# A change to a kernel

A Trainium2 kernel in Tile. Each change is traced through the code before it is run; then its result is given, and at the end why.

## The inputs

From the reference program:

~~~python
D_MODEL = 1024
BATCH = 1
SEQ = 512
DEPTH = 1
DEC_BATCH = 1
DEC_SEQ = 1024
PAST_LEN = 128
GRID_W = 64
D_CONV = 256
CONV_K = 31
D_POOL = 256
POOL_WINDOWS = (2, 4, 8, 16)
N_POOL_GROUPS = len(POOL_WINDOWS)
POOL_GROUP = D_POOL // N_POOL_GROUPS
D_SC = 256
SC_K = 3
N_HEADS = 4
HEAD_DIM = 64
D_ATT = N_HEADS * HEAD_DIM
WIN_ROWS = 8
WIN_COLS = 16
Q_BLOCK_COLS = 16
KEY_BLOCK_COLS = 32
N_BRANCH = 4
D_FF = 2816
FFN_K = 3
EPS = 1e-6
NEG_INF = -1e30
OFF_A = 0
OFF_B = OFF_A + 2 * D_CONV
OFF_C = OFF_B + D_POOL
OFF_D = OFF_C + 3 * D_SC
OFF_G = OFF_D + 3 * D_ATT
D_IN = OFF_G + N_BRANCH * D_MODEL
kernel_name = 'hybrid_gated_parallel_encoder'
_drawn_inputs = setup_inputs
def setup_inputs(seed: int = 0) -> dict:
    key = jax.random.key(seed)
    ks = jax.random.split(key, 24)
    f32 = jnp.float32
    def nrm(k, shape, s):
        return jax.random.normal(k, shape, f32) * s
    L = DEPTH
    return {
        'x_prompt': nrm(ks[0], (BATCH, SEQ, D_MODEL), 1.0),
        'x_sample': nrm(ks[1], (DEC_BATCH, DEC_SEQ, D_MODEL), 1.0),
        'norm1_g': 1.0 + nrm(ks[2], (L, D_MODEL), 0.05),
        'w_in': nrm(ks[3], (L, D_MODEL, D_IN), D_MODEL ** -0.5),
        'b_gate': nrm(ks[4], (L, N_BRANCH, D_MODEL), 0.1),
        'conv_a_w': nrm(ks[5], (L, CONV_K, D_CONV), CONV_K ** -0.5),
        'conv_a_b': nrm(ks[6], (L, D_CONV), 0.02),
        'ln_a_g': 1.0 + nrm(ks[7], (L, D_CONV), 0.05),
        'ln_a_b': nrm(ks[8], (L, D_CONV), 0.02),
        'w_out_a': nrm(ks[9], (L, D_CONV, D_MODEL), D_CONV ** -0.5),
        'pool_w': nrm(ks[10], (L, N_POOL_GROUPS, POOL_GROUP, POOL_GROUP), POOL_GROUP ** -0.5),
        'pool_scale': 1.0 + nrm(ks[11], (L, D_POOL), 0.1),
        'w_out_b': nrm(ks[12], (L, D_POOL, D_MODEL), D_POOL ** -0.5),
        'sc_w': nrm(ks[13], (L, SC_K, D_SC), SC_K ** -0.5),
        'w_out_c': nrm(ks[14], (L, D_SC, D_MODEL), D_SC ** -0.5),
        'rpb': nrm(ks[15], (L, N_HEADS, 2 * WIN_ROWS - 1, 2 * WIN_COLS - 1), 0.1),
        'w_out_d': nrm(ks[16], (L, D_ATT, D_MODEL), D_ATT ** -0.5),
        'w_o': nrm(ks[17], (L, D_MODEL, D_MODEL), D_MODEL ** -0.5),
        'norm2_g': 1.0 + nrm(ks[18], (L, D_MODEL), 0.05),
        'w_up': nrm(ks[19], (L, D_MODEL, 2 * D_FF), D_MODEL ** -0.5),
        'ffn_conv_w': nrm(ks[20], (L, FFN_K, 2 * D_FF), FFN_K ** -0.5),
        'w_down': nrm(ks[21], (L, D_FF, D_MODEL), D_FF ** -0.5),
        'final_g': 1.0 + nrm(ks[22], (D_MODEL,), 0.05),
    }
def setup_inputs(seed=0):
    import zlib
    import numpy as np
    out = dict(_drawn_inputs(seed))
    spreads = {}
    factors = {'conv_a_b': 5.028, 'ln_a_g': 3.304, 'ln_a_b': 8.0, 'rpb': 8.0}
    for name, (base, spread) in spreads.items():
        noise = np.random.default_rng([zlib.crc32(name.encode()), seed]).standard_normal(out[name].shape)
        drawn = base * np.exp(spread * noise) if base else spread * noise
        out[name] = jnp.asarray(drawn.astype(out[name].dtype))
    for name, factor in factors.items():
        out[name] = (out[name] * factor).astype(out[name].dtype)
    return out
~~~

## The kernel

This version passes the check below. Parts that the changes do not touch are left out, as marked.

~~~python
from contextlib import ExitStack
import itertools
import numpy as np
import concourse.bacc as bacc
import concourse.bass as bass
import concourse.tile as tile
from concourse import mybir
from concourse.bass_utils import run_bass_kernel_spmd
F32 = mybir.dt.float32
F32R = mybir.dt.float32r
I32 = mybir.dt.int32
AF = mybir.ActivationFunctionType
ALU = mybir.AluOpType
PSUM = bass.MemoryType.PSUM
P = 128
DM = 1024
SEQ_P, SEQ_S = 512, 1024
T = SEQ_P + SEQ_S
C = 512
NC = T // C
KT = DM // P
GW = 64
# ... lines 23 to 27 left out
WINDOWS = (2, 4, 8, 16)
HD = 64
PADW = 1584
OFF = (16, 544, 1056)
# ... lines 32 to 39 stand in the diff
LATE = ("T1", "B22", "T4")
IN_HL2 = [("T3", k) for k in range(4)]
NORM_D = 1
SC_AT = 4
ST = 3
EARLY = 5
PC = {}
_n = 0
for _name, _w in (
    ("g1", 8), ("g2", 8), ("gf", 8), ("bg", 32), ("cw", 62), ("cb", 2), ("lg", 2), ("lb", 2),
    ("ps", 2), ("sc", 6), ("fc", 132), ("iw", 2), ("ec", 32), ("cm", 128), ("rm", 24),
# ... lines 51 to 54 left out
NPAR = _n
def encoder(ctx, tc, xT, w_in, w_out, w_o, w_up, w_dn, par, rrel, outT):
    nc = tc.nc
    V, S, G, PE, SP = nc.vector, nc.scalar, nc.gpsimd, nc.tensor, nc.sync
    def dram(name, shape, dt=F32):
        return tc.dram_tile(shape, dt, name=name)
    def pool(stack, name, bufs, **kw):
        if name in ("cpool", "small"):
            return stack.enter_context(tc.tile_pool(name=name, bufs=bufs, **kw))
        return stack.enter_context(tc.tile_pool(name=name, bufs=bufs, reuse_waits="tile", **kw))
    gate_d = [dram(f"gate_d{d}", [P, NC, 4, C]) for d in range(8)]
    x2_d = [dram(f"x2_d{d}", [P, T]) for d in range(8)]
    f_d = [dram(f"f_d{j}", [P, T]) for j in range(NJ)]
# ... lines 68 to 74 stand in the diff
    cpool = pool(ctx, "cpool", 1)
    small = pool(ctx, "small", 3)
    NG = PC["gf"]
    pg = cpool.tile([P, NG], F32, name="pg")
    SP.dma_start(pg, par[:, :NG])
    pt = cpool.tile([P, NPAR - NG], F32, name="pt")
    ones = cpool.tile([P, P], F32, name="ones")
    V.memset(ones, 1.0)
    def pcols(name, a=0, n=1, rows=slice(None)):
        o = PC[name] + a
        return pg[rows, o : o + n] if o < NG else pt[rows, o - NG : o - NG + n]
    def pc(name, i=0):
        return pcols(name, i)
    ident = pcols("id", 0, P)
    def cols(k):
        return slice(k * P, (k + 1) * P)
    def ch(c):
        return slice(c * C, (c + 1) * C)
    def split(hi, lo, src):
        S.copy(hi, src)
        V.tensor_tensor(lo, src, hi.bitcast(F32), ALU.subtract)
    def split_scaled(hi, lo, src, scale):
        S.activation(hi, src, AF.Copy, scale=scale)
        V.scalar_tensor_tensor(lo, src, scale, hi.bitcast(F32), ALU.mult, ALU.subtract)
    def mm3(ps, w, ws, x, first, last, chain=False):
        kw = {"skip_group_check": True} if chain else {}
        PE.matmul(ps, w[0][:, ws], x[0], start=first, stop=False, **kw)
        PE.matmul(ps, w[0][:, ws], x[1], start=False, stop=False, **kw)
        PE.matmul(ps, w[1][:, ws], x[0], start=False, stop=last, **kw)
    def rsqrt(v, n):
# ... lines 105 to 108 left out
        for _ in range(3):
            V.scalar_tensor_tensor(t, y, -0.5, y, ALU.mult, ALU.mult)
            V.tensor_tensor(t, t, v, ALU.mult)
            V.scalar_tensor_tensor(y, t, 1.5, y, ALU.add, ALU.mult)
        return y
    def rms_scale(dg, ps, srcs, n_mean, n=C):
        nb = n // P
        for b in range(nb):
            for k, s in enumerate(srcs):
                PE.matmul(ps[:, b : b + 1], s[:, cols(b)], ones[:, 0:1], start=(k == 0), stop=(k == len(srcs) - 1))
        with tc.high_priority():
            v = small.tile([P, 4], F32, tag="rs_v", name="rs_v")[:, :nb]
            V.tensor_scalar(v, ps[:, 0:nb], 1.0 / n_mean, EPS, ALU.mult, ALU.add)
            y = rsqrt(v, nb)
            V.tensor_tensor(
                dg[:, :n].rearrange("p (a b) -> p a b", b=P),
                ident[:, None, :].broadcast_to([P, nb, P]),
# ... lines 126 to 131 stand in the diff
        rms_scale(dg, ps, srcs, n_mean, n)
        spread(dg, ps, n)
    wp = pool(ctx, "wp", 2)
    wdn, ff = {}, {}
    def wd_tiles(j, p):
        return [[p.tile([P, DM], F32R, tag=f"w{x}", name=f"wd{x}{j}") for x in ("hi", "lo")]]
    def load_wd(j, tiles):
        raw = wp.tile([P, DM], F32, tag="wraw", name=f"wdr{j}")
        SP.dma_start(raw, w_dn[j])
        wdn[j] = []
        for a, (hi, lo) in enumerate(tiles):
            n = DM // len(tiles)
            split(hi, lo, raw[:, a * n : (a + 1) * n])
# ... lines 145 to 154 left out
    with ExitStack() as outer:
        hlp = pool(outer, "hlp", 48)
        def hl(name):
            return hlp.tile([P, C], F32R, tag="hl", name=name)
        def load_w(src, nm, scale=None, cuts=()):
            raw = wp.tile([P, DM], F32, tag="wraw", name=f"wr_{nm}")
            whi = wp.tile([P, DM], F32R, tag="whi", name=f"wh_{nm}")
# ... lines 162 to 187 left out
        ops, pr = {}, {}
        class PairWeights:
            def __init__(self, nm, src, st):
                self.q, self.nm, self.src, self.st = {}, nm, src, st
            def prepare(self, j):
                for part in self.parts(j):
                    part()
            def parts(self, j):
                a, nm = {}, self.nm
                for n, src in zip("12", self.src(j)):
                    raw = wp.tile([P, DM], F32, tag="wraw", name=f"wr_{nm}{n}{j}")
                    SP.dma_start(raw, src)
                    a[n + "1"], a[n + "2"] = raw[:, :C], raw[:, C:]
                w = self.q[j] = {}
                def plain(n):
                    w[n] = hl(f"A{nm}{n}h{j}"), hl(f"A{nm}{n}l{j}")
                    split(*w[n], a[n])
                def combo(n, tag, x, y, op):
                    t = self.st(f"S{nm}{n}_{j}")
                    G.tensor_tensor(t, x, y, op)
                    return t
                def mixed(n, tag, t):
                    o = wp.tile([P, DM], F32R, tag=tag, name=f"S{nm}{n}s{j}")
                    w[n] = o[:, :C], o[:, C:]
                    split(*w[n], t)
                def rest():
                    sums()
                    plain("21")
                    plain("22")
                def sums():
                    s1 = combo("1", "whi", a["21"], a["22"], ALU.add)
                    s2 = combo("2", "whi", s1, a["11"], ALU.subtract)
                    mixed("2", "whi", s2)
                    s3 = combo("3", "wlo", a["11"], a["21"], ALU.subtract)
                    mixed("3", "wlo", s3)
                    mixed("1", "whi", s1)
                    s4 = combo("4", "wlo", a["12"], s2, ALU.subtract)
                    mixed("4", "wlo", s4)
                return [lambda: plain("11"), lambda: plain("12"), rest]
# ... lines 227 to 229 left out
        def open_zps(n):
            ups_stack.close()
            zps[0] = pool(ups_stack, f"zps{n}", n, space=PSUM)
        def ztile(name):
            return zps[0].tile([P, C], F32, tag="z", name=name)
        open_zps(8)
        def prompt(j, n, wq=wq):
            z = ztile(f"pp{wq.nm}{n}{j}")
            for k in range(KT):
                mm3(z, wq.q[j][f"{n}{1 + k // 4}"], cols(k % 4), pr[k], k == 0, k == KT - 1)
            return z
        def product(z, w, xn, first=True, chain=False):
            for k in range(4):
                mm3(z, w, cols(k), ops[xn, k], first and k == 0, k == 3, chain)
            return z
        h = [[None] * KT for _ in range(NC)]
        def gate_idx(i, d):
            return 18 + 8 * i + d
        gates = [(i, d) for d in range(8) for i in range(4)]
        def perm(x):
            return x.rearrange("p (j r c) -> p r j c", j=4, r=8)
# ... lines 251 to 264 stand in the diff
            def load_x(k, c):
                x[k, c] = tt(f"x{k}_{c}")
                SP.dma_start(x[k, c], xT[k * P : (k + 1) * P, ch(c)])
            raw0 = {}
            def x0(*ks):
                for k in ks:
                    load_x(k, 0)
                    raw0[k] = hl(f"rh{k}"), hl(f"rl{k}")
                    split_scaled(*raw0[k], x[k, 0], pc("g1", k))
            first = [load_w(w_in[12], "q0", HD**-0.5, (P, C)), load_w(w_in[14], "k0", None, (P, C))]
# ... lines 275 to 281 left out
                    x0(1)
            x0(2)
            for n in range(2):
                first[n][1](2)
# ... lines 286 to 296 stand in the diff
                for a in range(2):
                    w = tt(f"m{n}h{a}", F32R), tt(f"m{n}l{a}", F32R)
                    s = raw[:, a * C : (a + 1) * C]
# ... lines 300 to 305 stand in the diff
                if n in (0, 2):
# ... lines 307 to 328 stand in the diff
                split(*h[c][k], x[k, c])
            def qk_out(n, p, c, z):
                if c == 0:
                    t = go(f"{n}r{p}")
                    V.tensor_tensor(t, z, rbp, ALU.mult)
                    z = t
                hi, lo = go(f"{n}sh{p}{c}", F32R), go(f"{n}sl{p}{c}", F32R)
                if n == "q":
                    zz = z.rearrange("p (r j c) -> p r j c", r=8, j=4)
                    S.copy(perm(hi), zz)
                    V.tensor_tensor(perm(lo), zz, perm(hi).bitcast(F32), ALU.subtract)
                else:
                    split(hi, lo, z)
                for t, m in ((hi, "h"), (lo, "l")):
                    SP.dma_start(qk_d[n, p, m][:, ch(c)], t.bitcast(F32))
            z0 = {0: ztile("zt00"), 2: ztile("zt02")}
            for k in range(KT):
# ... lines 346 to 402 stand in the diff
                        SP.dma_start(
# ... lines 404 to 409 stand in the diff
                G.tensor_tensor(t3, b22, b12, ALU.subtract)
                V.tensor_tensor(b12, b12, b11, ALU.subtract)
                V.tensor_tensor(b22, b22, b12, ALU.subtract)
                G.tensor_tensor(b21, b21, b22, ALU.subtract)
                for n, src in (("T1", b12), ("T2", b22), ("T3", t3), ("T4", b21)):
                    hi, lo = tt(f"{n}h{k}", F32R), tt(f"{n}l{k}", F32R)
# ... lines 416 to 448 stand in the diff
                    nonlocal credit
                    credit = min(credit + gain, gain + 1.0)
                    while bg and credit >= 1.0:
                        bg.pop(0)()
                        credit -= 1.0
                plan = []
                def ftile(idx, evac):
                    plan.append((idx, evac))
                def then(fn):
                    plan.append(fn)
# ... lines 459 to 471 stand in the diff
                            ]
                        vv = ap.tile([P, 3, 2 * P], F32R, tag="vv", name=f"vv{nm}")
                        SP.dma_start(
                            vv[:, :nt].bitcast(F32),
                            vt_d[j, k0 // GW : k0 // GW + nk, :, p * 2 * P : (p + 1) * 2 * P].rearrange(
# ... lines 477 to 481 left out
                        for hh in range(2):
                            rows = slice(hh * HD, (hh + 1) * HD)
# ... lines 484 to 510 left out
                            S.activation(sv, sv, AF.Copy, scale=ri)
                            tp = mps.tile([P, C], F32, tag="m", name=f"tp{nm}{hh}")
                            for i in range(nt):
                                PE.transpose(tp[:, cols(i)], s[:, cols(i)], ident)
                            tv = tp[:, :n].rearrange("p (t q) -> p t q", q=P)
                            split(ph[:, :nt, hh, :], pl[:, :nt, hh, :], tv)
                        o = sps.tile([P, C], F32, tag="s", name=f"o{nm}")
                        ov = o[:, 0:256]
                        for i in range(nt):
                            a, b = (x[:, i].rearrange("p a b -> p (a b)") for x in (ph, pl))
                            PE.matmul(ov, vv[:, i, :P], a, start=(i == 0), stop=False)
                            PE.matmul(ov, vv[:, i, :P], b, start=False, stop=False)
# ... lines 523 to 542 stand in the diff
                        for j in range(4):
                            then(lambda kd=kd, j=j: bg.append(lambda: step(*kd, j)))
                def conv_branch(i):
                    sig = {}
                    def ev_g(c, z):
                        sig[c] = go(f"sig{i}{c}")
                        S.activation(sig[c], z, AF.Sigmoid)
# ... lines 550 to 561 stand in the diff
                    ftile(4 + i, ev)
                    def sums():
                        xb, s1, s2 = t["xb"], big(f"pa{i}"), big(f"pb{i}")
                        a, b = 9, 1575
                        V.tensor_tensor(s1[:, a:b], xb[:, a - 1 : b - 1], xb[:, a:b], ALU.add)
                        src, dst = s1, s2
                        for lev in range(1, 4 if i else 2):
                            st = 1 << (lev - 1)
                            a, b = a + st, b - st
                            rows = slice(0, P) if (i and lev < 3) else slice(HD, P)
                            V.tensor_tensor(
                                dst[rows, a:b], src[rows, a - st : b - st], src[rows, a + st : b + st], ALU.add
                            )
                            src, dst = dst, src
                        s_lo, s_hi = dst, src
                        halves = ((s_lo, slice(0, HD)), (s_hi, slice(HD, P)))
                        for c0, e0 in ((OFF[0], 0), (OFF[1], 0), (OFF[0] + C - 8, 8), (HI - 8, 8)):
                            for s, rows in halves:
                                e = pcols("ec", i * 16 + e0, 8, rows)
                                V.tensor_tensor(s[rows, c0 : c0 + 8], s[rows, c0 : c0 + 8], e, ALU.mult)
                        for s, rows in halves:
                            V.scalar_tensor_tensor(
                                s_lo[rows, LO:HI], s[rows, LO:HI], pcols("iw", i, 1, rows), xb[rows, LO:HI],
                                ALU.mult, ALU.subtract,
                            )
                        pw = pcols("pw", i * P, P)
# ... lines 588 to 603 stand in the diff
                    def conv():
                        pr = t["pr"]
                        cc = t["cc"] = big(f"cc{i}")
                        a = cc[:, LO:HI]
                        S.activation(a, pr[:, LO:HI], AF.Copy, scale=pc("sc", i * 3 + 1))
                        V.scalar_tensor_tensor(a, pr[:, LO - 1 : HI - 1], pc("sc", i * 3), a, ALU.mult, ALU.add)
                        V.scalar_tensor_tensor(a, pr[:, LO + 1 : HI + 1], pc("sc", i * 3 + 2), a, ALU.mult, ALU.add)
# ... lines 611 to 667 stand in the diff
                    glu, acc[i] = (cvp.tile([P, PADW], F32, tag="cv", name=f"{n}{i}") for n in ("glu", "acc"))
                    pads(glu, 16)
                    for c in range(NC):
                        SP.dma_start(glu[:, OFF[c] : OFF[c] + C], glu_d[i][:, ch(c)])
                    a = acc[i][:, LO:HI]
                    yield
                    for k in range(CONV_K):
                        g = glu[:, LO + k - 15 : HI + k - 15]
                        w = pc("cw", i * CONV_K + k)
# ... lines 677 to 683 stand in the diff
                acc[0] = cvp.tile([P, PADW], F32, tag="cv", name="accn0")
                SP.dma_start(acc[0][:, LO:HI], acc_d)
                yield
                t = {}
                def center(c):
                    cs = slice(OFF[c], OFF[c] + C)
                    mu = ztile(f"mu{c}")
                    for i in range(2):
                        PE.matmul(mu, ones, acc[i][:, cs], start=(i == 0), stop=(i == 1))
                    sq = []
                    for i in range(2):
                        V.scalar_tensor_tensor(
                            acc[i][:, cs], mu, -1.0 / 256, acc[i][:, cs], ALU.mult, ALU.add
                        )
                        q = go(f"lsq{c}{i}")
                        S.activation(q, acc[i][:, cs], AF.Square)
                        sq.append(q)
                    G.tensor_tensor(sq[0], sq[0], sq[1], ALU.add)
                    t[c] = sq[0]
                def scale(c):
                    rb = ztile(f"rbl{c}")
                    dg = go(f"dgl{c}")
                    rms_scale(dg, rb, [t[c]], 256)
                    t[c] = dg, rb
                def apply(c):
                    spread(*t[c])
                    for i in range(2):
# ... lines 711 to 719 stand in the diff
                ):
                    fn(c)
                    yield
            step = side()
            bs = {}
# ... lines 725 to 733 stand in the diff
                y, wz, xz = (ztile(f"{m}g{n}") for m in "ywx")
                product(y, w["11"], "B11", True, True)
                a = go(f"ga{n}")
                S.copy(a, y)
                if not end:
                    wg.prepare(n + 1)
                def plain(s, gate):
                    z = prompt(n, s, wg)
                    gate_out(*gate, 0, z, go(f"gp{s}{n}"))
# ... lines 743 to 776 left out
                product(wz, w["22"], "T4", False, True)
                V.tensor_tensor(u2, wz, u2, ALU.add)
# ... lines 779 to 781 left out
                gate_out(*ga, 2, y, go(f"gr{n}"))
                tick(TAPS - 5)
            for _ in step:
# ... lines 785 to 797 stand in the diff
                        SP.dma_start(g, gate_d[d][:, c])
                        for i in range(4):
                            z = ztile(f"y{d}{c}{i}")
                            for k in range(2):
                                mm3(z, w, cols(i * 2 + k), bs[i, k, c], k == 0, k == 1)
                            V.tensor_tensor(g[:, i], z, g[:, i], ALU.mult)
                        G.tensor_tensor(g[:, 0], g[:, 0], g[:, 1], ALU.add)
                        G.tensor_tensor(g[:, 2], g[:, 2], g[:, 3], ALU.add)
                        V.tensor_tensor(merged[d][:, ch(c)], g[:, 0], g[:, 2], ALU.add)
                    w0, w1 = rest.next(), rest.next()
                    merged += [big(f"m{d}") for d in range(2)]
                    for c in range(NC):
# ... lines 810 to 822 left out
                accs = [rb0, xt("nacc1"), xt("nacc2")]
# ... lines 824 to 851 left out
                def norm2(c):
                    ps, dg = ztile(f"rb2_{c}"), xt(f"dg2_{c}")
# ... lines 854 to 868 left out
                    return hl2p.tile([P, C], F32R, tag="hl", name=name)
# ... lines 870 to 927 left out
        def load_late():
            for n in LATE:
                for k in range(4):
                    t = et(f"late{n}{k}")
                    SP.dma_start(body(t), late_d[n, k])
                    ops[n, k] = tuple(hl3p.tile([P, C], F32R, tag="hl", name=f"{n}{x}{k}") for x in "hl")
                    split(*ops[n, k], body(t))
        for j in range(NJ):
# ... lines 936 to 940 left out
            def scaled(n, z):
# ... lines 942 to 948 left out
            def add(name, z, y):
# ... lines 950 to 957 left out
            def conv(r, f):
# ... lines 959 to 970 left out
            p1 = prod("11", "B11")
# ... lines 972 to 1012 left out
        ys = [ytile(f"yp0{d}") for d in range(8)]
# ... lines 1014 to 1016 left out
    with ExitStack() as p4:
# ... lines 1018 to 1032 left out
        def finish(c, ys, x3, x3p2, t0, n, on_pool):
# ... lines 1034 to 1042 left out
            def norm():
                rb = ytile(f"rb4_{c}{t0}")
                rms_bcast(acc, rb, [acc], DM, n)
                rs = dn.tile([P, C], F32, tag="acc4", name=f"rs4{c}{t0}", bufs=2)
                S.copy(rs[:, :n], rb[:, :n])
                final = c == NC - 1 and t0 > 0
                for d in range(8):
                    x = x3[d][:, ts]
                    if d in on_pool:
                        S.activation(x, x, AF.Copy, scale=pc("gf", d))
                        G.tensor_tensor(x, x, rs[:, :n], ALU.mult)
                    else:
                        V.scalar_tensor_tensor(x, x, pc("gf", d), (rb if final else rs)[:, :n], ALU.mult, ALU.mult)
                    if d % 2:
                        o = outT[(d - 1) * P : (d + 1) * P, c * C + t0 : c * C + t0 + n]
                        SP.dma_start(o.rearrange("(a p) t -> p a t", p=P), x3p2[d // 2][:, :, ts])
            return evac, norm
        for c in range(NC):
            if c:
                fetch(c, 0)
                fetch(c, 1)
                ys = [ytile(f"yp{c}{d}") for d in range(7)]
# ... lines 1065 to 1087 left out
            if c == NC - 1:
# ... lines 1089 to 1091 left out
                ys = [ytile(f"yq{d}") for d in range(8)]
# ... lines 1093 to 1104 left out
def _constants():
    ec = np.ones((P, 2, 16), np.float32)
    iw = np.ones((P, 2), np.float32)
    for g, w in enumerate(WINDOWS):
        rows, i = slice((g % 2) * 64, (g % 2) * 64 + 64), g // 2
        iw[rows, i] = 1.0 / w
        for t in range(8):
            ec[rows, i, t] = w / (min(t, w // 2) + w // 2)
            right = 7 - t
# ... lines 1114 to 1132 left out
def kernel(**inp):
# ... lines 1134 to 1153 left out
    par = np.concatenate([parts[k] for k in PC], 1)
# ... lines 1155 to 1177 left out
~~~

## The check

Each version is built for the chip and then run in the instruction-level simulator with its race detector on. The run must end, and the outputs must be finite and agree with the reference within bounds. A version can fail by a data race, a semaphore race, a deadlock, NaN or inf, wrong values, a read of memory that it has not written, or a refusal by the build. The simulator fills memory that was never written with NaN and refuses most reads of bytes that still belong to an earlier tile. Tile gives a tile its slot at its first write; tiles of one tag take their slots in the order in which the code first writes them, while other ready work may be reordered; a deadlock over slots is found when the kernel is built.

## Change 1, to the kernel above

~~~diff
--- before.py
+++ after.py
@@ -32,8 +32,8 @@
 LO, HI = 16, 1568
 CB = (0, 8, 24, 32)
 RL = 520
-STEPS = 0.7
-TAPS = 6
+STEPS = 0.95
+TAPS = 5
 TPA = 40
 TPN = 34
 NBIG = 9
@@ -68,7 +68,7 @@
     qk_d = {(n, p, x): dram(f"{n}{x}_d{p}", [P, T]) for n in "qk" for p in range(2) for x in "hl"}
     vt_d = dram("vt_d", [4, T // GW, 32, 4 * P])
     t_d = {(n, k): dram(f"t_d{n}{k}", [2, P, C]) for n in ("T1", "T2", "T3", "T4") for k in range(4)}
-    bs_d = {(i, k, c): dram(f"bs_d{i}{k}{c}", [2, P, C]) for i in range(4) for k in range(2) for c in range(NC)}
+    bs_d = {(i, k, c): dram(f"bs_d{i}{k}{c}", [P, C]) for i in range(4) for k in range(2) for c in range(NC)}
     glu_d = [dram(f"glu_d{i}", [P, T]) for i in range(2)]
     acc_d = dram("acc_d", [P, HI - LO])
     late_d = {(n, k): dram(f"late_d{n}{k}", [P, C]) for n in LATE for k in range(4)}
@@ -126,6 +126,7 @@
                 y[:, :, None].broadcast_to([P, nb, P]),
                 ALU.mult,
             )
+        return y
     def spread(dg, ps, n=C):
         PE.matmul(ps[:, :n], ones, dg[:, :n], start=True, stop=True)
     def rms_bcast(dg, ps, srcs, n_mean, n=C):
@@ -251,14 +252,15 @@
         def pads(x, w):
             for a, b in ((LO - w, LO), (OFF[0] + C, OFF[1]), (HI, HI + w)):
                 G.memset(x[:, a:b], 0.0)
-        def spill(i, k, c, hi, lo):
-            for t, m in ((hi, 0), (lo, 1)):
-                SP.dma_start(bs_d[i, k, c][m], t.bitcast(F32))
+        pairs = [(gates[2 * n], gates[2 * n + 1]) for n in range(16)]
+        def keep(ins):
+            return tc.keep_in_program_order(ins)
+        tp = None
+        def tt(name, dt=F32):
+            return tp.tile([P, C], dt, tag="t", name=name)
         with ExitStack() as pha:
             tp = pool(pha, "tp", TPA)
             go1 = pool(pha, "go1", 8)
-            def tt(name, dt=F32):
-                return tp.tile([P, C], dt, tag="t", name=name)
             def go(name, dt=F32):
                 return go1.tile([P, C], dt, tag="go", name=name)
             x = {}
@@ -286,11 +288,8 @@
                 if n == 0:
                     x0(3)
             x0(4, 5, 6, 7)
-            SP.dma_start(pt, par[:, NG:])
-            for k in range(KT):
-                load_x(k, 1)
             more = []
-            for n, (idx, scale) in enumerate(((13, HD**-0.5), (15, None))):
+            def more_w(n, idx, scale):
                 raw = wp.tile([P, DM], F32, tag="wraw", name=f"wr_m{n}")
                 SP.dma_start(raw, w_in[idx])
                 halves = []
@@ -300,6 +299,33 @@
                     split(*w, s) if scale is None else split_scaled(*w, s, scale)
                     halves.append(w)
                 more.append(halves)
+            stat, sq = {}, {}
+            def square(k, c):
+                q = tt(f"sq0_{c}{k}")
+                S.activation(q, x[k, c], AF.Square)
+                if k in (0, 4):
+                    sq[c, k] = q
+                else:
+                    a = sq[c, k & 4]
+                    (V if c == 1 and k > 4 else G).tensor_tensor(a, a, q, ALU.add)
+            more_w(0, 13, HD**-0.5)
+            for k in range(4):
+                load_x(k, 1)
+            more_w(1, 15, None)
+            SP.dma_start(pt, par[:, NG:])
+            for k in range(4, KT):
+                load_x(k, 1)
+            for k in range(KT):
+                square(k, 1)
+            vw = [[tt(f"vw{m}{a}", F32R) for a in range(4)] for m in "hl"]
+            for t in range(2):
+                raw = wp.tile([P, DM], F32, tag="wraw", name=f"wr_v{t}")
+                SP.dma_start(raw, w_in[16 + t])
+                for a in range(4):
+                    hi, lo = (vw[m][a].rearrange("p (k t d) -> p k t d", k=2, t=2)[:, :, t, :] for m in range(2))
+                    split(hi, lo, raw[:, a * 256 : (a + 1) * 256].rearrange("p (k d) -> p k d", k=2))
+            for k in range(KT):
+                square(k, 0)
             for k in range(KT):
                 load_x(k, 2)
             def quad_w(n, k):
@@ -307,22 +333,11 @@
                     return first[n // 2][0], cols(k)
                 return more[n // 2][k // 4], cols(k % 4)
             QUAD = (("q", 0), ("q", 1), ("k", 0), ("k", 1))
-            stat = {}
-            def stats(c):
-                accs = []
-                for k in range(KT):
-                    q = tt(f"sq0_{c}{k}")
-                    S.activation(q, x[k, c], AF.Square)
-                    if k in (0, 4):
-                        accs.append(q)
-                    else:
-                        (V if c == 1 and k > 4 else G).tensor_tensor(accs[-1], accs[-1], q, ALU.add)
-                stat[c] = accs
             def scale(c):
                 ps = ztile(f"rb0_{c}")
                 dg = tt(f"dg0_{c}")
-                rms_scale(dg, ps, stat[c], DM)
-                stat[c] = dg, ps
+                y = rms_scale(dg, ps, [sq[c, 0], sq[c, 4]], DM)
+                stat[c] = dg, ps, y
             def norm(k, c):
                 V.scalar_tensor_tensor(x[k, c], x[k, c], pc("g1", k), stat[c][1], ALU.mult, ALU.mult)
                 h[c][k] = hl(f"hh{k}_{c}"), hl(f"hl{k}_{c}")
@@ -346,57 +361,30 @@
                 for n in (0, 2):
                     w, ws = quad_w(n, k)
                     mm3(z0[n], w, ws, raw0[k], k == 0, k == KT - 1)
-            stats(0)
-            stats(1)
             for n in (1, 3):
                 z0[n] = ztile(f"zt0{n}")
                 for k in range(KT):
                     w, ws = quad_w(n, k)
                     mm3(z0[n], w, ws, raw0[k], k == 0, k == KT - 1)
-                    if n == 1 and k == 2:
+                    if n == 3 and k == 5:
+                        scale(1)
+                    if n == 3 and k == 6:
                         scale(0)
-                    if n == 1 and k == KT - 1:
-                        spread(*stat[0])
-                        rbp = tt("rbp")
-                        S.copy(rbp, stat[0][1])
-                    if n == 3 and k == 3:
-                        scale(1)
-            spread(*stat[1])
-            for c in (1, 2):
-                zz = [ztile(f"zt{c}{n}") for n in range(4)]
-                for k in range(KT):
-                    norm(k, c)
-                    for n in range(4):
-                        w, ws = quad_w(n, k)
-                        mm3(zz[n], w, ws, h[c][k], k == 0, k == KT - 1)
-                    if c == 1 and k < 4:
-                        qk_out(*QUAD[k], 0, z0[k])
-                    if c == 1 and k == 0:
-                        stats(2)
-                    if c == 1 and k == 5:
-                        scale(2)
-                if c == 1:
-                    spread(*stat[2])
-                for n in range(4):
-                    qk_out(*QUAD[n], c, zz[n])
-            vw = [[tt(f"vw{m}{a}", F32R) for a in range(4)] for m in "hl"]
-            for t in range(2):
-                raw = wp.tile([P, DM], F32, tag="wraw", name=f"wr_v{t}")
-                SP.dma_start(raw, w_in[16 + t])
-                for a in range(4):
-                    hi, lo = (vw[m][a].rearrange("p (k t d) -> p k t d", k=2, t=2)[:, :, t, :] for m in range(2))
-                    split(hi, lo, raw[:, a * 256 : (a + 1) * 256].rearrange("p (k d) -> p k d", k=2))
-            def value_tile(c, b):
+            def value_tile(c, b, hc, ys=None):
                 z = ztile(f"zv{c}{b}")[:, :256]
                 for k in range(KT):
-                    xh, xl = (y[:, cols(b)] for y in h[c][k])
+                    xh, xl = (y[:, cols(b)] for y in hc[k])
                     wh, wl = (vw[m][k // 2][:, (k % 2) * 256 : (k % 2) * 256 + 256] for m in range(2))
                     PE.matmul(z, xh, wh, start=(k == 0), stop=False)
                     PE.matmul(z, xh, wl, start=False, stop=False)
                     PE.matmul(z, xl, wh, start=False, stop=(k == KT - 1))
                 o = go(f"vs{c}{b}", F32R)
                 oo = o.rearrange("t (p h d) -> t p h d", p=2, h=2)
-                split(oo[:, :, 0], oo[:, :, 1], z.rearrange("t (p d) -> t p d", p=2))
+                zz = z.rearrange("t (p d) -> t p d", p=2)
+                if ys is None:
+                    split(oo[:, :, 0], oo[:, :, 1], zz)
+                else:
+                    split_scaled(oo[:, :, 0], oo[:, :, 1], zz, ys[:, b : b + 1])
                 for r in range(2):
                     for j in range(4):
                         lo = r * GW + CB[j]
@@ -404,6 +392,35 @@
                             vt_d[j, c * 8 + b * 2 + r],
                             o[lo : lo + 32, :].bitcast(F32),
                         )
+            for b in range(4):
+                value_tile(0, b, raw0, stat[0][2])
+                if b == 1:
+                    spread(*stat[1][:2])
+                    spread(*stat[0][:2])
+                    rbp = tt("rbp")
+                    S.copy(rbp, stat[0][1])
+                if b > 1:
+                    with tc.high_priority():
+                        norm(b - 2, 1)
+                    for n in (2 * b - 4, 2 * b - 3):
+                        qk_out(*QUAD[n], 0, z0[n])
+            for c in (1, 2):
+                zz = [ztile(f"zt{c}{n}") for n in range(4)]
+                for k in range(KT):
+                    if c == 2 or k > 1:
+                        with tc.high_priority():
+                            norm(k, c)
+                    for n in range(4):
+                        w, ws = quad_w(n, k)
+                        mm3(zz[n], w, ws, h[c][k], k == 0, k == KT - 1)
+                    if c == 1:
+                        square(k, 2)
+                    if c == 1 and k == 7:
+                        scale(2)
+                if c == 1:
+                    spread(*stat[2][:2])
+                for n in range(4):
+                    qk_out(*QUAD[n], c, zz[n])
             def operands(k):
                 b11, b12, b21, b22 = x[k, 1], x[k, 2], x[k + 4, 1], x[k + 4, 2]
                 t3 = tt(f"T3_{k}")
@@ -416,33 +433,32 @@
                     split(hi, lo, src)
                     for t, m in ((hi, 0), (lo, 1)):
                         SP.dma_start(t_d[n, k][m], t.bitcast(F32))
-            for c in (1, 2, 0):
+            for c in (1, 2):
                 for b in range(4):
-                    value_tile(c, b)
+                    value_tile(c, b, h[c])
                     if c == 1:
+                        operands(b)
+                    else:
                         for k in (2 * b, 2 * b + 1):
-                            V.scalar_tensor_tensor(x[k, 0], x[k, 0], pc("g1", k), rbp, ALU.mult, ALU.mult)
+                            keep(V.scalar_tensor_tensor(x[k, 0], x[k, 0], pc("g1", k), rbp, ALU.mult, ALU.mult))
                             h[0][k] = pr[k] = hl(f"hh{k}_0"), hl(f"hl{k}_0")
                             split(*h[0][k], x[k, 0])
-                    if c == 2:
-                        operands(b)
-        with ExitStack() as mixer:
-            bigp = pool(mixer, "bigp", NBIG - 1)
-            def big(name):
-                return bigp.tile([P, PADW], F32, tag="big", name=name)
-            open_zps(4)
-            with ExitStack() as p1:
+        tp = None
+        tstack = outer.enter_context(ExitStack())
+        with ExitStack() as p1:
+                open_zps(4)
                 sps = pool(p1, "sps1", 2, space=PSUM)
                 mps = pool(p1, "mps1", 2, space=PSUM)
-                gop = pool(p1, "gop", 7)
-                ap = pool(p1, "ap", 2)
-                kp = pool(p1, "kp", 2)
+                bigp = pool(p1, "bigp", 3, side="right")
+                gop = pool(p1, "gop", 5, side="right")
+                att = p1.enter_context(ExitStack())
+                ap = pool(att, "ap", 2)
+                kp = pool(att, "kp", 2)
+                qp = pool(att, "qp", 4)
+                def big(name):
+                    return bigp.tile([P, PADW], F32, tag="big", name=name)
                 def go(name, dt=F32):
                     return gop.tile([P, C], dt, tag="go", name=name)
-                def branch(i, k, c, src, scaled=None):
-                    hi, lo = go(f"bh{i}{k}{c}", F32R), go(f"bl{i}{k}{c}", F32R)
-                    split(hi, lo, src) if scaled is None else split_scaled(hi, lo, src, scaled)
-                    spill(i, k, c, hi, lo)
                 bg = []
                 credit = 0.0
                 def pump(gain):
@@ -459,13 +475,16 @@
                 def attention_pair(p):
                     t = {}
                     def step(base, r0, kr0, nk, rmi, j):
-                        qh, ql, kh, kl, ot, R = (t[x] for x in ("qh", "ql", "kh", "kl", "ot", "R"))
+                        qh, ql, kh, kl, R = (t[x] for x in ("qh", "ql", "kh", "kl", "R"))
                         nt = nk // 4
                         n = nk * 32
                         qc = (base + r0 * GW) // C
                         qcols = slice(qc * C + j * P, qc * C + (j + 1) * P)
                         k0 = base + kr0 * GW
                         nm = f"{p}{qc}{j}"
+                        if j == 0:
+                            t["ot"] = ap.tile([P, C], F32, tag="ot", name=f"ot{p}{qc}")
+                        ot = t["ot"]
                         def win(x):
                             return x[:, k0 : k0 + nk * GW].rearrange("p (r c) -> p r c", c=GW)[
                                 :, :, CB[j] : CB[j] + 32
@@ -523,20 +542,18 @@
                             PE.matmul(ov, vv[:, i, P:], a, start=False, stop=(i == nt - 1))
                         for hh in range(2):
                             rows = slice(hh * HD, (hh + 1) * HD)
-                            dst = ot[rows, ch(qc)].rearrange("p (r c) -> p r c", c=GW)[:, :, 16 * j : 16 * j + 16]
+                            dst = ot[rows].rearrange("p (r c) -> p r c", c=GW)[:, :, 16 * j : 16 * j + 16]
                             src = o[rows, hh * P : (hh + 1) * P].rearrange("p (r c) -> p r c", c=16)
                             (S.copy if hh else V.tensor_copy)(dst, src)
                         if j == 3:
-                            branch(3, p, qc, ot[:, ch(qc)])
+                            SP.dma_start(bs_d[3, p, qc], ot)
                     def start():
                         for n in "qk":
                             for m in "hl":
-                                pl_, tag = (bigp, "big") if n == "q" else (kp, "k")
-                                t[n + m] = pl_.tile([P, PADW], F32R, tag=tag, name=f"{n}{m}{p}")
-                                SP.dma_start(t[n + m][:, :T].bitcast(F32), qk_d[n, p, m])
+                                t[n + m] = (qp if n == "q" else kp).tile([P, T], F32R, tag=n, name=f"{n}{m}{p}")
+                                SP.dma_start(t[n + m].bitcast(F32), qk_d[n, p, m])
                         t["R"] = ap.tile([P, 2, RL], F32, tag="R", name=f"R{p}", bufs=1)
                         SP.dma_start(t["R"], rrel[p])
-                        t["ot"] = big(f"ot{p}")
                     then(start)
                     kinds = [(0, 0, 0, 8, None), (SEQ_P, 0, 0, 12, 0), (SEQ_P, 8, 4, 12, 1)]
                     for kd in kinds:
@@ -550,12 +567,11 @@
                     def ev_v(c, z):
                         V.tensor_tensor(sig[c], z, sig[c], ALU.mult)
                         SP.dma_start(glu_d[i][:, ch(c)], sig[c])
-                    ftile(2 + i, ev_g)
-                    ftile(i, ev_v)
+                    return (lambda: ftile(2 + i, ev_g)), (lambda: ftile(i, ev_v))
                 def pool_branch(i):
                     t = {}
                     def ev(c, z):
-                        if c == 0:
+                        if c == 1:
                             t["xb"] = big(f"xb{i}")
                             pads(t["xb"], 16)
                         S.copy(t["xb"][:, OFF[c] : OFF[c] + C], z)
@@ -588,16 +604,18 @@
                         for c in range(NC):
                             m = mps.tile([P, C], F32, tag="m", name=f"pm{i}{c}")
                             PE.matmul(m, pw, s_lo[:, OFF[c] : OFF[c] + C], start=True, stop=True)
-                            branch(1, i, c, m, pc("ps", i))
+                            o = go(f"ob{i}{c}")
+                            S.activation(o, m, AF.Copy, scale=pc("ps", i))
+                            SP.dma_start(bs_d[1, i, c], o)
                     then(sums)
                 def short_branch(i):
                     t = {}
                     def ev_gc(c, z):
-                        if c == 0:
+                        if c == 1:
                             t["gc"] = big(f"gc{i}")
                         S.copy(t["gc"][:, ch(c)], z)
                     def ev_xv(c, z):
-                        if c == 0:
+                        if c == 1:
                             t["pr"] = big(f"pr{i}")
                             pads(t["pr"], 1)
                         V.tensor_tensor(t["pr"][:, OFF[c] : OFF[c] + C], z, t["gc"][:, ch(c)], ALU.mult)
@@ -611,57 +629,69 @@
                     def ev_gb(c, z):
                         o = t["cc"][:, OFF[c] : OFF[c] + C]
                         V.tensor_tensor(o, z, o, ALU.mult)
-                        branch(2, i, c, o)
-                    return (lambda: (ftile(8 + i, ev_gc), ftile(10 + i, ev_xv), then(conv))), (lambda: ftile(6 + i, ev_gb))
+                        SP.dma_start(bs_d[2, i, c], o)
+                    return (
+                        lambda: ftile(8 + i, ev_gc),
+                        lambda: (ftile(10 + i, ev_xv), then(conv)),
+                        lambda: ftile(6 + i, ev_gb),
+                    )
+                def operand_loads():
+                    nonlocal tp
+                    att.close()
+                    tp = pool(tstack, "tpb", TPN)
+                    for n in ("T2", "T3", "T1", "T4"):
+                        for k in range(4):
+                            ops[n, k] = tt(f"{n}gh{k}", F32R), tt(f"{n}gl{k}", F32R)
+                            for m in range(2):
+                                SP.dma_start(ops[n, k][m].bitcast(F32), t_d[n, k][m])
+                cb = [conv_branch(i) for i in range(2)]
+                sh = [short_branch(i) for i in range(2)]
+                cb[0][0]()
+                cb[0][1]()
                 attention_pair(0)
-                conv_branch(0)
-                conv_branch(1)
+                cb[1][0]()
                 pool_branch(0)
+                cb[1][1]()
                 pool_branch(1)
                 attention_pair(1)
-                sh = [short_branch(i) for i in range(2)]
                 sh[0][0]()
+                sh[0][1]()
                 sh[1][0]()
-                sh[0][1]()
+                sh[0][2]()
                 sh[1][1]()
+                sh[1][2]()
                 todo = [x for x in plan if isinstance(x, tuple)]
                 early = Weights([(w_in[idx], f"i{idx}") for idx, _ in todo])
+                wg = PairWeights("g", lambda n: tuple(w_in[gate_idx(*g)] for g in pairs[n]), lambda name: tt(name))
+                left = len(todo)
                 for item in plan:
                     if not isinstance(item, tuple):
                         item()
                         continue
                     idx, evac = item
                     w = early.next()
-                    for c in range(NC):
+                    left -= 1
+                    for c in (1, 2, 0):
                         z = ztile(f"z{idx}_{c}")
                         for k in range(KT):
                             mm3(z, w, cols(k), h[c][k], k == 0, k == KT - 1)
                         evac(c, z)
                         pump(STEPS)
-                while bg:
-                    bg.pop(0)()
+                        if left < 3 and not bg and tp is None:
+                            operand_loads()
+                assert tp is not None
         for k in range(4):
             ops["B11", k], ops["B21", k], ops["B22", k] = h[1][k], h[1][k + 4], h[2][k + 4]
         open_zps(8)
         with ExitStack() as phb:
-            tp = pool(phb, "tpb", TPN)
-            go1 = pool(phb, "gob", 8)
-            cvp = pool(phb, "cvp", 2)
-            def tt(name, dt=F32):
-                return tp.tile([P, C], dt, tag="t", name=name)
+            cvp = pool(phb, "cvp", 2, side="right")
+            go1 = pool(phb, "gob", 8, side="right")
             def go(name, dt=F32):
                 return go1.tile([P, C], dt, tag="go", name=name)
             def gate_out(i, d, c, src, o):
                 S.activation(o, src, AF.Sigmoid, bias=pc("bg", i * 8 + d))
                 SP.dma_start(gate_d[d][:, c, i, :], o)
-            pairs = [(gates[2 * n], gates[2 * n + 1]) for n in range(16)]
-            wg = PairWeights("g", lambda n: tuple(w_in[gate_idx(*g)] for g in pairs[n]), tt)
             wg.prepare(0)
-            for n in ("T2", "T3", "T1", "T4"):
-                for k in range(4):
-                    ops[n, k] = tt(f"{n}gh{k}", F32R), tt(f"{n}gl{k}", F32R)
-                    for m in range(2):
-                        SP.dma_start(ops[n, k][m].bitcast(F32), t_d[n, k][m])
             def side():
                 acc = {}
                 for i in range(2):
@@ -677,7 +707,7 @@
                         if k == 0:
                             S.activation(a, g, AF.Identity, bias=pc("cb", i), scale=w)
                         else:
-                            V.scalar_tensor_tensor(a, g, w, a, ALU.mult, ALU.add)
+                            keep(V.scalar_tensor_tensor(a, g, w, a, ALU.mult, ALU.add))
                         yield
                     if i == 0:
                         SP.dma_start(acc_d, a)
@@ -711,9 +741,7 @@
                         a = acc[i][:, OFF[c] : OFF[c] + C]
                         V.tensor_tensor(a, a, t[c][1], ALU.mult)
                         S.activation(a, a, AF.Silu, bias=pc("lb", i), scale=pc("lg", i))
-                        hi, lo = go(f"ch{i}{c}", F32R), go(f"cl{i}{c}", F32R)
-                        split(hi, lo, a)
-                        spill(0, i, c, hi, lo)
+                        SP.dma_start(bs_d[0, i, c], a)
                 for fn, c in (
                     (center, 0), (scale, 0), (center, 1), (apply, 0), (scale, 1), (center, 2),
                     (apply, 1), (scale, 2), (apply, 2),
@@ -725,9 +753,10 @@
             def load_bs(c):
                 for i in range(4):
                     for k in range(2):
+                        t = go(f"bs{i}{k}{c}")
+                        SP.dma_start(t, bs_d[i, k, c])
                         bs[i, k, c] = hl(f"bh{i}{k}{c}"), hl(f"bl{i}{k}{c}")
-                        for m in range(2):
-                            SP.dma_start(bs[i, k, c][m].bitcast(F32), bs_d[i, k, c][m])
+                        split(*bs[i, k, c], t)
             for n, (ga, gb) in enumerate(pairs):
                 w = wg.q[n]
                 end = n + 1 == len(pairs)
@@ -785,13 +814,14 @@
                 pass
             load_bs(1)
             load_bs(2)
+            tstack.close()
         with ExitStack() as mixer:
             bigp = pool(mixer, "bigp2", NBIG)
             def big(name):
                 return bigp.tile([P, PADW], F32, tag="big", name=name)
             with ExitStack() as p2:
                 with ExitStack() as p2a:
-                    gp = pool(p2a, "gp", 3)
+                    gp = pool(p2a, "gp", 3, side="right")
                     merged = []
                     def merge(d, c, w):
                         g = gp.tile([P, 4, C], F32, tag="g", name=f"g{d}{c}")
~~~

### Trace

1. Hunks, in order.
 - Constants: STEPS 0.7 to 0.95, TAPS 6 to 5. TPA stays 40, TPN stays 34.
 - `bs_d` becomes one [P, C] DRAM tile each, fp32 without hi/lo.
 - `rms_scale` returns `y`.
 - `spill` is removed. `pairs` and `tt` move up, `keep` is new, and `tt` reads an outer `tp`.
 - Phase A: `more_w` (tag "t"), `square`, `x[k,1]` loads, `vw` (8 tiles of tag "t") and squares of c=0 now all come before `load_x(k, 2)`.
 - `scale` takes `sq`. `stats` is removed.
 - Quad loop: in n == 3, `scale(1)` moves to k == 5 and `scale(0)` moves in at k == 6.
 - `value_tile` gets `hc` and `ys`. The c=0 values come from `raw0` scaled by `y`. `norm`, `square(k, 2)` and `scale(2)` are rearranged.
 - `operands` moves to c=1 and the x[k,0] rescale to c=2.
 - p1: bigp 3, gop 5 (right side), new `qp`, `att` closed early, `ot` per chunk, and `operand_loads` opening "tpb".
 - Branch outputs are stored as fp32. Chunk order is (1, 2, 0).
 - Phase B: the pools move right and the T loads precede `wg.prepare(0)`. `load_bs` goes through `go` and `split`. `tstack.close()` is added and gp moves right.

2. Value arithmetic for c=0. `raw0` holds x·g1 unnormalised. The output has tokens on partitions, and `ys[:, b : b + 1]` is a [P,1] rsqrt for the same tokens. `split_scaled` reads z from PSUM with one PSUM tensor input, while the scalar and `hi` are in SBUF. That is legal for VectorE and the value is right. `small` has 3 buffers, and only three scales run in phase A, so `y` of c=0 can keep its slot until value_tile(0,3) and no other scale waits for it.

3. PSUM in phase A, 8 banks of tag "z". The live tiles are z0[0..3], rb0_1 and rb0_0 (6), with zv00 and zv01 making 8. zv02 needs a release, and zv00 is evacuated through `y` alone. At c=1 there are four zt plus rb0_1 plus rb0_2, 6 in all. This closes.

4. hl, 48 slots: raw0 16, h[1] 16, h[2] 16. h[0] is written at c=2, after value_tile(0,3) has released raw0. This closes too.

5. Tag "t" of pool `tp`, 40 slots, `tp = pool(pha, "tp", TPA)`. Which tiles are long-lived, and when is each first written? In code order:
 - x[0..7,0]: 8 slots. Last use is `V.scalar_tensor_tensor(x[k, 0], x[k, 0], pc("g1", k), rbp, ...)` in the c=2 value loop.
 - more_w(0): m0h0, m0l0, m0h1, m0l1, total 12. Last use is through quad_w(1, k) in the c=2 loop.
 - x[0..3,1]: total 16. more_w(1): total 20. x[4..7,1]: total 24. The last uses of x[k,1] are `norm(k, 1)` and `operands`.
 - squares of c=1: k=0 and k=4 are kept as sq[1,0] and sq[1,4], total 26. The other six are added in and freed.
 - vw: 8, total 34. Last use is in value_tile(2, 3).
 - squares of c=0: two kept, total 36, with the passing ones using the remaining slots and freeing them.
 - x[0..7,2]: eight more. Four fit, total 40. x[4,2] to x[7,2] need four releases.

6. Where do four releases come from? The four sq accumulators are read last by the `ones[:, 0:1]` matmuls in `rms_scale`, in scale(1) and scale(0). Those matmuls read sq and `ones` and write a PSUM tile, and need no new "t" tile. So x[4,2] and x[5,2] take the slots of one pair, x[6,2] and x[7,2] those of the other. The loads complete. Occupancy is now 24 (x) + 8 (m) + 8 (vw) = 40, and all slots are full.

7. The next "t" tile in code order is `dg = tt(f"dg0_{c}")` for c=1, first written by `V.tensor_tensor(dg[:, :n]...)`. Which of the 40 can be released without it?
 - x[k,0] waits on rbp, a later "t" tile copied from the result of `spread(*stat[0][:2])`, which needs dg0_0, itself after dg0_1.
 - x[k,1] waits on `norm(k, 1)`, which reads stat[1][1] after `spread(*stat[1][:2])`, which reads dg0_1.
 - x[k,2] waits on `norm(k, 2)` and `operands`; stat[2] needs dg0_2.
 - the m tiles wait on `mm3(zz[n], w, ws, h[c][k], ...)` with h[1] and h[2], which come from `norm`.
 - vw waits on value_tile of c=1 and c=2, again from h[1] and h[2].
 Every one of the 40 releases depends on dg0_1 being written, and dg0_1 needs a release.

8. Could `tc.high_priority()` around the dg write let dg0_1 take a slot before x[7,2]? Tiles of one tag are first written in code order, and all eight `load_x(k, 2)` stand before the quad loop that calls `scale(1)`. Priority does not change that order. Even with one stray slot, dg0_1 and dg0_0 could pass through it in turn, but rbp would then hold it and the squares of chunk 2 would find none.

9. Does the old order agree with the count? There vw was written after both c loops, so 24 + 8 + 4 accumulators + 1 passing = 37, and the dg tiles and rbp fitted within 40. The early vw adds exactly the eight tiles that fill it. Lines 275 to 281 are unprinted; at best they hold more of x0 and `first`, which could only add users. `load_w` uses `wp` in what is printed.

10. Remaining places.
 - Pumps: credit is 1.95 before pair 0, 12 pumps pop 12 steps leaving 0.40, and pair 1 empties at its 13th pump, in the item with left = 1. So `operand_loads` runs and the assert holds.
 - bigp with 3 slots: xb, pa, pb, then gc0, pr0, cc0, gc1 (gc0 free), pr1, cc1, which fits.
 - After att closes, the bytes are hlp 98304 + tpb 69632 + wp 24576 + right 29248 = 221760. The old phase B had 98304 + 69632 + 24576 + 16384 + 12672 = 221568, so growth is 192 bytes. Adding constants of about 4 KiB stays below 229376, though NPAR is partly unprinted.
 - tpb: T tiles take 32 and leave 2. s3 waits for mixed("1"), which does not need s3, and s4 waits for mixed("3"). No cycle.
 - `load_bs(0)` is in unprinted lines, so its go/hl ordering is undecided.
 - `keep_in_program_order` and `side=` are builder calls whose handling is not shown; the Trainium skill does not say.

11. Weighing: the cycle on tag "t" in step 7 holds on every schedule, because 24 + 8 + 8 equals the 40 slots and the next tile in order gates all their releases. A refusal of an unfamiliar builder call would be met earlier but nothing printed supports it. Expected result: the build reports a deadlock over the slots of pool `tp` at dg0_1.

Verdict before the run: it deadlocks (chance of passing: 10 in 100).

### Result

The version deadlocked.

~~~text
DeadlockException: Deadlock detected!
Tile wr_i3_1652 (needed by I-1655, InstDMACopy from kernel.py::167) is waiting for a slot of tag 'wraw' of pool 'wp' (bufs=2); all of that tag's slots are held by wr_i0_1565, wr_i2_1559.
Tile wh_i2_1560 (needed by I-1563, InstTensorCopy from kernel.py::94) is waiting for a slot of tag 'whi' of pool 'wp' (bufs=2); all of that tag's slots are held by wh_k0_189, wh_q0_186.
Tile dg0_1_477 (needed by I-500, InstTensorTensor from kernel.py::123) is waiting for a slot of tag 't' of pool 'tp' (bufs=40); all of that tag's slots are held by m0h0_259, m0h1_263, m0l0_260, m0l1_264, m1h0_277, m1h1_281, m1l0_278, m1l1_282, vwh0_316, vwh1_317, vwh2_318, vwh3_319, vwl0_320, vwl1_321, vwl2_322, vwl3_323, x0_0_194, x0_1_267, x0_2_366, x1_0_206, x1_1_269, x1_2_368, x2_0_215, x2_1_271, x2_2_370, x3_0_224, x3_1_273, x3_2_372, x4_0_233, x4_1_286, x4_2_374, x5_0_239, x5_1_288, x5_2_376, x6_0_245, x6_1_290, x6_2_378, x7_0_251, x7_1_292, x7_2_380.
If the tiles on a line above must be live at the same time, raise bufs= for their tag or give some of them another tag.
  line 1202, in kernel: with tile.TileContext(nc) as tc, ExitStack() as ctx:
~~~

## Trying a fix

Step 7 found this fault: in the third line of the message `dg0_1_477` waits for tag 't' of pool 'tp' (bufs=40), held by 24 x, 8 m and 8 vw tiles. The 'wraw' and 'whi' lines follow from it. `rbp` and the squares of chunk 2 make the same slip and also need the 'go' slots.

~~~diff
--- before.py
+++ after.py
@@ -302,5 +302,5 @@
             stat, sq = {}, {}
             def square(k, c):
-                q = tt(f"sq0_{c}{k}")
+                q = (go if c == 2 else tt)(f"sq0_{c}{k}")
                 S.activation(q, x[k, c], AF.Square)
                 if k in (0, 4):
@@ -336,5 +336,5 @@
             def scale(c):
                 ps = ztile(f"rb0_{c}")
-                dg = tt(f"dg0_{c}")
+                dg = go(f"dg0_{c}")
                 y = rms_scale(dg, ps, [sq[c, 0], sq[c, 4]], DM)
                 stat[c] = dg, ps, y
@@ -398,5 +398,5 @@
                     spread(*stat[1][:2])
                     spread(*stat[0][:2])
-                    rbp = tt("rbp")
+                    rbp = go("rbp")
                     S.copy(rbp, stat[0][1])
                 if b > 1:
~~~

No pool grows. Until the m tiles leave after chunk 2's products, tag 't' needs no further slot; `T3_0` then finds eight free. Of the eight 'go' slots, rbp, two square sums and dg0_2 take at most four for long, and the stored q, k and value tiles leave by DMA. The main remaining risk is the left-out call of `load_bs(0)`, whose new staging tiles may wait on 'hl' slots; pool placement on two sides and the space total come next. Chance of passing: 66 in 100.

The patched version passed the check.

The patched version, not run on a chip, passed, so the left-out call of `load_bs(0)` and the pool placement hold too. The patch cures the fault and keeps all of change 1. It gives up some freedom: the temporaries share eight 'go' slots with the q, k and value outputs. No run tested the three hunks singly. Writing `vw` after the chunk loops would also free slots, but would undo the early values.

## Why change 1 failed

Tiles of one tag are first written in code order, by the stated Tile rule, so a full tag is safe only if one holder can be released without the next tile. The passing kernel wrote `vw` after both chunk loops, so 32 long-lived tiles left 8 slots for the square sums, the dg tiles and `rbp`. That the `wp` waits follow from this one is likely, as `Weights` is left out.

On a chip. The build stops while the instructions are being ordered, so no program exists and nothing reaches a chip.

The trace in hindsight. The forecast was right. Steps 5 to 7 decided it, and their count and cycle hold. Step 5 names the rescale as the last use of `x[k, 0]`, but `split(*h[0][k], x[k, 0])` after it still reads the tile; this changes neither the count nor the cycle. Recounts agree: 37 for the old order in step 9, and in step 10 the 13th pump and 221760 against 221568 bytes. Step 2's lifetime of `y` rests on left-out `rsqrt` lines, and step 10's 4 KiB of constants on a partly unprinted NPAR. The failing run does not settle the first. The pass of the patched version, which changes no pool size, supports both, and with them the `keep_in_program_order` and `side=` calls and the order around `load_bs(0)`.

To carry over. When a change moves the first writes of long-lived tiles earlier in a shared tag, recount the tiles live at each later first write of that tag, and check that a slot is free there or that at least one holder can be released without the tile about to be written.
